# A change to a kernel

A Trainium2 kernel in raw Bass. Each change is traced through the code before it is run; then its result is given, and at the end why.

## The inputs

From the reference program:

~~~python
D_MODEL = 1024
BATCH = 1
SEQ = 256
DEPTH = 2
HEAD_DIM = 64
ATTN_SCALE = HEAD_DIM ** -0.5
SWA_HEADS = D_MODEL // 128
SWA_KV_HEADS = SWA_HEADS // 4
SWA_GROUP = SWA_HEADS // SWA_KV_HEADS
SWA_WINDOW = 128
SWA_BLOCK = 128
SC_WIDTH = D_MODEL // 2
SC_KSIZE = 3
MOBA_HEADS = D_MODEL // 128
MOBA_BLOCK = 256
MOBA_TOPK = 3
MOBA_QCHUNK = 32
N_ALIBI_HEADS = SWA_HEADS + MOBA_HEADS
FFN_HIDDEN = -(-8 * D_MODEL // (3 * 256)) * 256
ALPHA = (2 * DEPTH) ** 0.25
BETA = (8 * DEPTH) ** -0.25
LN_EPS = 1e-5
A_Q = SWA_HEADS * HEAD_DIM
A_KV = SWA_KV_HEADS * HEAD_DIM
C_QKV = MOBA_HEADS * HEAD_DIM
PROJ_SIZES = (A_Q, A_KV, A_KV,
              SC_WIDTH, SC_WIDTH, SC_WIDTH,
              C_QKV, C_QKV, C_QKV,
              D_MODEL, D_MODEL, D_MODEL)
PROJ_SPLITS = tuple(int(s) for s in np.cumsum(PROJ_SIZES)[:-1])
PROJ_WIDTH = int(sum(PROJ_SIZES))
GRID_W = 64
CTX_LEN = 256
N_MIXERS = 2
N_A_LAYERS = (DEPTH + 1) // 2
N_B_LAYERS = DEPTH // 2
CHUNK = 64
def setup_inputs(seed=0):
    out = dict(first_inputs(seed))
    for name, value in second_inputs(seed + 1).items():
        if name != "x":
            out[name + "_2"] = value
    return out
def setup_inputs(seed=0):
    import zlib
    import numpy as np
    out = dict(_drawn_inputs(seed))
    spreads = {}
    factors = {'attn_sinks': 8.0,
     'norm_mix_g_2': 5.526,
     'norm_ffn_g_2': 5.124,
     'final_norm_g_2': 2.714,
     'mlstm_conv_b_2': 8.0,
     'mlstm_igate_b_2': 8.0,
     'mlstm_head_norm_g_2': 8.0,
     'ret_group_norm_g_2': 8.0}
    for name, (base, spread) in spreads.items():
        noise = np.random.default_rng([zlib.crc32(name.encode()), seed]).standard_normal(out[name].shape)
        drawn = base * np.exp(spread * noise) if base else spread * noise
        out[name] = jnp.asarray(drawn.astype(out[name].dtype))
    for name, factor in factors.items():
        out[name] = (out[name] * factor).astype(out[name].dtype)
    return out
~~~

## The kernel

This version passes the check below. Parts that the changes do not touch are left out, as marked.

~~~python
import concourse.bass as bass
from concourse import mybir
from contextlib import ExitStack
F32 = mybir.dt.float32
U32 = mybir.dt.uint32
ALU = mybir.AluOpType
ACT = mybir.ActivationFunctionType
X_AXIS = mybir.AxisListType.X
P = 128
D = 1024
KT = D // P
SEQ = 256
TT = SEQ // P
DEPTH = 2
ALPHA = (2 * DEPTH) ** 0.25
# ... lines 16 to 21 left out
HALF = 512
HIDDEN = 2816
FFN_TILES = HIDDEN // P
RING = 6
PANEL = 4096
# ... lines 27 to 35 left out
class BankPlan:
    REL, EV, TICK, HOLD = "rel", "ev", "tick", "hold"
# ... lines 38 to 76 left out
    def full(self, stage, key, i=0):
        _, v, per, _, _ = self.units[stage, key]
        return i * per + v
    def free(self, stage, key, i=0):
        _, _, _, u, per = self.units[stage, key]
        return i * per + (u + 1)
    def emptied(self, stage, key, i=0):
# ... lines 84 to 87 left out
        self.eng, self.sem, self.n = eng, sem, 0
# ... lines 89 to 92 left out
def view(ap, *dims):
    names = "abcd"[:len(dims)]
    return ap.rearrange(f"p ({' '.join(names)}) -> p {' '.join(names)}", **dict(zip(names[1:], dims[1:])))
# ... lines 96 to 100 left out
SEVEN = (1, 6, 5, 2, 3, 7, 4)
# ... lines 102 to 105 left out
    banks = (("A", (5, 6)), ("B", (3, 7)), ("C", (1, 2)), ("D", (4,)))
# ... lines 107 to 128 left out
def out_steps(tiles):
    R, last, steps = BankPlan.REL, tiles[-1], []
# ... lines 131 to 141 left out
    banks = (("A", (5, 6)), ("B", (3, 7)), ("C", (1, 2)), ("D", (4,)))
    return [banks[n] for n in (2, 0, 1, 3)] if i == 0 else banks
def plan_second(banks):
    R = BankPlan.REL
# ... lines 146 to 154 left out
        for key in BESIDE0.get(h, ()):
# ... lines 156 to 172 left out
        for key in BESIDE1.get(h, ()):
# ... lines 174 to 191 left out
def plan_moe(banks, layer):
    R, EV = BankPlan.REL, BankPlan.EV
# ... lines 194 to 198 left out
    for kind, e in expert_steps():
        if kind in "guy" and besides(layer, kind, e):
            order += [BankPlan.TICK, (kind, e)]
        elif kind in "guy":
# ... lines 203 to 212 left out
def second_block(nc, ctx, banks, I, K, out, S):
    def sb(name, shape, dt=F32):
        return ctx.enter_context(nc.sbuf_tensor(name, shape, dt))
    def sem(name):
        return ctx.enter_context(nc.semaphore(name))
    ring, arena, ht, x, c, lnp, const, st = (S[n] for n in ("ring", "arena", "ht", "x", "c", "lnp", "const", "st"))
# ... lines 219 to 221 left out
    psum, pe_done, panel_in = S["psum"], S["pe_done"], S["panel_in"]
# ... lines 223 to 323 left out
    def sync(sp, load_panel):
# ... lines 325 to 331 left out
        def experts(layer):
# ... lines 333 to 339 left out
            for kind, e in rest[:3] + [("u", 1)] + rest[3:]:
# ... lines 341 to 353 left out
                for h in range(2):
# ... lines 355 to 357 left out
                    sp.dma_start(view(ring[:, slot, :], PANEL // D, D), rows[:, 4 * h:4 * h + 4, :]
                                 ).then_inc(panel_in[slot], 32)
# ... lines 360 to 375 left out
    def gpsimd(pool):
# ... lines 377 to 391 left out
        for h in range(HEADS):
            if h == 1:
                pool.wait_ge(pe_done, banks.full("mix0", ("aT",)))
# ... lines 395 to 397 left out
        pool.wait_ge(pe_done, banks.full("mix0", ("o", 1, 3)))
# ... lines 399 to 404 left out
        pool.wait_ge(pe_done, banks.full("mix1", ("hT", LAT, 3)))
        pool.dma_start(arena[:, 12288:14848], K["ret"]).then_inc(Q["ret_loaded"], 16)
        pool.dma_start(arena[:, 14848:15360], K["rope"]).then_inc(Q["ret_loaded"], 16)
        pool.wait_ge(pe_done, banks.full("mix1", ("g", 1, 3)))
        pool.dma_start(gb[:, LAT, :], mods_rows[1, 0:1, 0:D].to_broadcast([P, D])).then_inc(gb_in, 16)
        pool.wait_ge(pe_done, banks.full("exp1", ("g", 1)))
        pool.dma_start(c[:, 0, :], I["final_norm_g_2"].rearrange("(a d) -> a d", a=1).to_broadcast([P, D])
                       ).then_inc(Q["gain_loaded"], 16)
    def tensor(pe):
        mm, panel, state, transposes = nc.tensor.matmul, S["panel"], S["state"], S["transposes"]
        open_bank, wait_emptied = S["open_bank"], S["wait_emptied"]
# ... lines 416 to 424 left out
        def factors(c, k, slot, made_left, made_right):
            row = view(slot[:, 4 * (c in (2, 4)) + k, :], 2, 2, P)[:, :, 1 if c in (4, 7) else 0, :]
            left = made_left[c][:, k] if c in made_left else row
            a = SEQ * (c == 3)
            right = made_right[c][:, k, :] if c in made_right else hT[:, 4 * (c in (2, 3)) + k, a:a + SEQ]
            return left, right
        def project(stage, keys, slot, lhs):
            for t, key in keys:
                bank = open_bank(pe, stage, key)
                for k in range(KT):
                    last = mm(bank, lhs[:, k, P * t:P * t + P], slot[:, k, :], start=k == 0, stop=k == KT - 1)
                last.then_inc(pe_done, 1)
# ... lines 437 to 445 left out
        for i in range(4):
# ... lines 447 to 449 left out
            for name, two in unit_banks(i):
                bank = open_bank(pe, "mix0", ("qk", i, name))
                for j, c in enumerate(two):
# ... lines 453 to 456 left out
                    for k in range(4):
                        left, right = factors(c, k, slot, qk_left, qk_right)
# ... lines 459 to 462 left out
        bank = open_bank(pe, "mix0", ("gr",))
# ... lines 464 to 467 left out
        bank = open_bank(pe, "mix0", ("rb",))
# ... lines 469 to 476 left out
        def key_value(i):
# ... lines 478 to 480 left out
            for name, two in unit_banks(i):
                bank = open_bank(pe, "mix1", ("kv", i, name))
                for j, c in enumerate(two):
# ... lines 484 to 488 left out
                    for k in range(4):
                        left, right = factors(c, k, state["kv"], kv_left, kv_right)
# ... lines 491 to 507 left out
        bank = open_bank(pe, "mix0", ("rbb",))
# ... lines 509 to 511 left out
        bank = open_bank(pe, "mix0", ("aT",))
# ... lines 513 to 770 left out
    def scalar(act):
        step, full_bank, wait_emptied = S["astep"], S["full_bank"], S["wait_emptied"]
# ... lines 773 to 802 left out
        def take(stage, key, dst, func=ACT.Copy, part=None, scale=1.0, i=0):
            bank, freed = full_bank(act, stage, key, i)
            bank = bank if part is None else bank[:, 0:part]
            if len(dst.shape) == 3:
                bank = view(bank, dst.shape[1], dst.shape[2])
            A(dst, bank, func, scale=scale).then_inc(freed, 1)
# ... lines 809 to 823 left out
        act.wait_ge(S["x_ready"], TT * DEPTH + 1)
# ... lines 825 to 847 left out
        for kind, n, t in BEFORE0:
            gate_out(n, t)
        bank, freed = full_bank(act, "mix0", ("aT",))
# ... lines 851 to 854 left out
        for h in range(HEADS + 1):
            if h < HEADS:
                w = wbuf[h % 2]
                act.wait_ge(rows_in[h % 2], 16 * (h // 2 + 1))
                if h >= 2:
                    act.wait_ge(pe_done, banks.full("mix0", ("h", h - 2, 3)))
# ... lines 861 to 958 left out
        step(A(logg_t, logg_t, ACT.Exp, scale=-1.0))
# ... lines 960 to 964 left out
        act.wait_ge(pe_done, banks.full("mix1", ("kv", 5, "D")))
        def ret_gate(n, t):
            take("mix1", ("g", n, t), rg[:, t - 2, HALF * n:HALF * n + HALF], ACT.Silu)
        for h in range(HEADS + 1):
            if h < HEADS:
                if h >= 2:
                    act.wait_ge(pe_done, banks.full("mix1", ("o", h - 2)))
# ... lines 972 to 1003 left out
    def vector(dve):
        V = nc.vector
        step, full_bank, wait_emptied = S["vstep"], S["full_bank"], S["wait_emptied"]
        TS, STT, TTo = V.tensor_scalar, V.scalar_tensor_tensor, V.tensor_tensor
# ... lines 1008 to 1038 left out
        def diagonals(stage, layer, part, src):
            buf = gate_diag_of(stage)
            for m, (s, n) in enumerate((s, n) for s in src for n in range(2)):
                if m >= buf.shape[1]:
                    dve.wait_ge(pe_done, banks.full(stage, ("gbc", src[(m - 2) // 2], m % 2)))
# ... lines 1044 to 1046 left out
        def tiles_out(layer, src, tiles, gates):
# ... lines 1048 to 1050 left out
            for t in tiles:
# ... lines 1052 to 1055 left out
                for n in range(2):
# ... lines 1057 to 1059 left out
                    wait_emptied(dve, stage, ("wo", n, t))
# ... lines 1061 to 1094 left out
        def query_key_panel(n):
            n_panel = banks.stage_panels["mix0"][0] + n
            dve.wait_ge(panel_in[n_panel % RING], 32 * (n_panel // RING + 1))
            w = view(ring[:, n_panel % RING, :], KT, 2, 2, P)
            return [w[:, 4 * c:4 * c + 4, :, r, :] for c in range(2) for r in range(2)]
        b11, b12, b21, b22 = (hT[:, 4 * r:4 * r + 4, SEQ * c:SEQ * c + SEQ] for r in range(2) for c in range(2))
        a11, a21, a12, a22 = query_key_panel(0)
        TTo(qk_right[5], b12, b11, ALU.subtract).then_inc(Q["h0_sums_ready"], 1)
        TTo(qk_left[5], a21, a22, ALU.add).then_inc(Q["qk_sums_ready"], 1)
        dve.wait_ge(Q["h0_sums_ready"], 1)
        TTo(qk_right[6], b22, qk_right[5], ALU.subtract).then_inc(Q["h0_sums_ready"], 1)
        dve.wait_ge(Q["qk_sums_ready"], 1)
        TTo(qk_left[6], qk_left[5], a11, ALU.subtract).then_inc(Q["qk_sums_ready"], 1)
        dve.wait_ge(Q["qk_sums_ready"], 2)
        TTo(qk_left[3], a12, qk_left[6], ALU.subtract).then_inc(Q["qk_sums_ready"], 1)
        TTo(qk_right[7], b22, b12, ALU.subtract).then_inc(Q["h0_sums_ready"], 1)
        TTo(a21, a11, a21, ALU.subtract).then_inc(Q["qk_sums_ready"], 1)
        dve.wait_ge(Q["h0_sums_ready"], 2)
        TTo(qk_right[4], qk_right[6], b21, ALU.subtract).then_inc(Q["h0_sums_ready"], 1)
# ... lines 1114 to 1132 left out
        def second_sums():
            dve.wait_ge(pe_done, banks.full("mix0", ("qk", 1, "A")) + 1)
            a11, a21, a12, a22 = query_key_panel(1)
            TTo(qk_left[5], a21, a22, ALU.add).then_inc(Q["qk_sums_ready"], 1)
            dve.wait_ge(Q["qk_sums_ready"], 5)
            TTo(qk_left[6], qk_left[5], a11, ALU.subtract).then_inc(Q["qk_sums_ready"], 1)
            dve.wait_ge(Q["qk_sums_ready"], 6)
            TTo(qk_left[3], a12, qk_left[6], ALU.subtract).then_inc(Q["qk_sums_ready"], 1)
            TTo(a21, a11, a21, ALU.subtract).then_inc(Q["qk_sums_ready"], 1)
        def query_key_parts(i):
# ... lines 1143 to 1157 left out
            TTo(to[1][0], sum_167, part[4], ALU.subtract).then_inc(freed["D"], 1)
# ... lines 1159 to 1183 left out
        bank, freed = full_bank(dve, "mix0", ("gr",))
        TS(gate_rows, bank, gate_bias, None, ALU.add).then_inc(freed, 1)
        wait_emptied(dve, "mix0", ("gr",))
        bank, freed = full_bank(dve, "mix0", ("rb",))
# ... lines 1188 to 1191 left out
        STT(out=t_rows[64:128, :], in0=gate_rows[64:128, :], scalar=-1.0, in1=gate_rows[64:128, :], op0=ALU.mult,
            op1=ALU.max).then_inc(Q["abs_ready"], 1)
        step(V.memset(one_rows, 1.0))
        dve.wait_ge(Q["softplus_ready"], 1)
        step(STT(out=lf_rows[0:64, :], in0=gate_rows[64:128, :], scalar=0.0, in1=t_rows[64:128, :], op0=ALU.min,
                 op1=ALU.subtract))
# ... lines 1198 to 1206 left out
        step(STT(out=b_rows[0:64, :], in0=b_rows[0:64, :], scalar=-1.0, in1=lf_rows[0:64, :], op0=ALU.mult,
                 op1=ALU.subtract))
# ... lines 1209 to 1211 left out
        bank, freed = full_bank(dve, "mix0", ("rbb",))
# ... lines 1213 to 1304 left out
        def moe(layer):
# ... lines 1306 to 1320 left out
            TTo(lv, lv, spread(mx, EXPERTS), ALU.subtract).then_inc(Q["shift_ready"], 1)
# ... lines 1322 to 1443 left out
        def key_value_sums(n):
            n_panel = banks.stage_panels["mix1"][0] + 2 + n
            dve.wait_ge(panel_in[n_panel % RING], 32 * (n_panel // RING + 1))
            if n:
                dve.wait_ge(pe_done, banks.full("mix1", ("kv", 2 * n - 1, "A")) + 1)
            w = view(ring[:, n_panel % RING, :], KT, 2, 2, P)
            a11, a21, a12, a22 = (w[:, 4 * c:4 * c + 4, :, r, :] for c in range(2) for r in range(2))
            s1, s2, s4 = (kv_left[m] for m in (5, 6, 3))
            TTo(s1, a21, a22, ALU.add).then_inc(Q["kv_sums_ready"], 1)
            dve.wait_ge(Q["kv_sums_ready"], 4 * n + 1)
            TTo(s2, s1, a11, ALU.subtract).then_inc(Q["kv_sums_ready"], 1)
            dve.wait_ge(Q["kv_sums_ready"], 4 * n + 2)
            TTo(s4, a12, s2, ALU.subtract).then_inc(Q["kv_sums_ready"], 1)
            TTo(a21, a11, a21, ALU.subtract).then_inc(Q["kv_sums_ready"], 1)
        def key_value_parts(i):
# ... lines 1459 to 1472 left out
            TTo(kv_tile(i, 1, 0), sum_167, part[4], ALU.subtract).then_inc(freed["D"], 1)
# ... lines 1474 to 1478 left out
        b11, b12, b21, b22 = (hT[:, 4 * r:4 * r + 4, SEQ * c:SEQ * c + SEQ] for r in range(2) for c in range(2))
        for n, (out, in0, in1) in enumerate(((kv_right[5], b12, b11), (kv_right[6], b22, kv_right[5]),
                                             (kv_right[7], b22, b12), (kv_right[4], kv_right[6], b21))):
            TTo(out, in0, in1, ALU.subtract).then_inc(Q["hT_sums_ready"], 1)
# ... lines 1483 to 1485 left out
        STT(out=logg_t, in0=logg, scalar=-1.0, in1=logg, op0=ALU.mult, op1=ALU.max).then_inc(Q["logg_abs_ready"], 1)
# ... lines 1487 to 1504 left out
        STT(out=logg, in0=logg, scalar=0.0, in1=logg_t, op0=ALU.min, op1=ALU.subtract).then_inc(Q["logg_ready"], 1)
# ... lines 1506 to 1572 left out
        bank, freed = full_bank(dve, "mix1", ("yT", 3))
# ... lines 1574 to 1579 left out
        for t in range(TT):
            STT(out=x[:, t, :], in0=x[:, t, :], scalar=rs[:, 2 + t:3 + t], in1=c[:, 0, :], op0=ALU.mult,
                op1=ALU.mult).then_inc(Q["final_ready"], 1)
    return {"sync": sync, "gpsimd": gpsimd, "tensor": tensor, "scalar": scalar, "vector": vector}
def program(nc, I, K, out):
    banks = BankPlan()
    R, EV = BankPlan.REL, BankPlan.EV
# ... lines 1587 to 1590 left out
    def sevens(q, count=1):
        steps = []
        for n in range(q, q + count):
            for name, _ in product_banks(n):
                steps += [("sv", n, name)] + [BankPlan.TICK] * (name == "A")
            steps += [R]
        return steps
    def branch(kind):
        return [(f"m{kind}", m) for m in range(4)] + [R]
    layer = [(BankPlan.HOLD, BANKS - 1, ("adaG",))] + [("xT", t, m) for t in range(TT) for m in range(2)]
    layer += sevens(FIRST["b"]) + [("par",)] + sevens(FIRST["b"] + 1, 2)
    layer += [("aq", 0), ("aq", 1), R, ("ak",), ("av",), R, EV] + [("sa", h) for h in range(HEADS)]
    layer += sevens(FIRST["cq"]) + sevens(FIRST["ck"]) + [EV] + [("cv", 0), ("cv", 1), R] + [("sc", h) for h in range(HEADS)]
# ... lines 1604 to 1610 stand in the diff
        layer += {0: [("adaT", 0)], 1: [("adaT", 1)], 2: [("adaT", 2)], 6: [("adaG",), R], 8: [("adaGT",)]}.get(p, [])
    layer += [EV] * 4 + [("dn", c) for c in SEVEN] + [R]
# ... lines 1613 to 1619 stand in the diff
        plan_second(banks)
    w_in, w_out = I["w_in"], I["w_out"]
    ctx = ExitStack()
    with ctx:
        def sb(name, shape, dt=F32):
            return ctx.enter_context(nc.sbuf_tensor(name, shape, dt))
        def sem(name):
            return ctx.enter_context(nc.semaphore(name))
        ring = sb("ring", [P, RING, PANEL])
        arena = sb("arena", [P, 16384])
        ht = sb("ht", [P, 4096])
# ... lines 1631 to 1646 left out
        psum = ctx.enter_context(nc.psum_tensor("psum", [P, BANKS, HALF], F32))
# ... lines 1648 to 1653 left out
        gate_a = view(ht[:, 2048:4096], 8, SEQ)
# ... lines 1655 to 1661 left out
        ada_acc, ada_g = view(spare[:, :], 2, 2, HALF), arena[:, 8448:8704]
# ... lines 1663 to 1665 left out
        S_PLACES = [
            [ht[:, 2048:3072], ht[:, 3072:4096], c[:, 0, :]],
            [arena[:, 3072:4096], arena[:, 4096:5120], arena[:, 5120:6144]],
            [ht[:, 2048:3072], ht[:, 3072:4096], arena[:, 6912:7936]],
# ... lines 1670 to 1687 left out
        def tiles_of(q):
            if q < 3:
                four = bpart[:, q]
            elif q < 5:
                four = (cq, ck)[q - 3]
            elif q < FIRST["ff"]:
# ... lines 1694 to 1698 left out
                    ((0, 6656), (1, 6784), (2, 9472), (3, 6912), (10, 6656), (11, 6784))}
        hid_sums = view(arena[:, 9984:14208], 3, PAIRS, P)
        w_sums = [[view(spare[:, 0:1024], 2, HALF), view(spare[:, 1024:2048], 2, HALF), view(arena[:, 14208:15232], 2, HALF)],
# ... lines 1702 to 1708 stand in the diff
        par_rows, par2_rows = par_both[:, 0:128], par_both[:, 128:256]
        rmax, nmax, sums, recip, sink_e = (st[:, 16 * n:16 * n + 16] for n in range(5))
        nsink = st[:, 80:96]
# ... lines 1712 to 1716 left out
        panel_in = [sem(f"panel_in_{s}") for s in range(RING)]
        pe_done = sem("pe_done")
        bank_free = [sem(f"bank_free_{b}") for b in range(BANKS)]
        dve_step, act_step = sem("dve_step"), sem("act_step")
        x_loaded, const_loaded, par_loaded = sem("x_loaded"), sem("const_loaded"), sem("par_loaded")
        dist_loaded, par_rest_loaded = sem("dist_loaded"), sem("par_rest_loaded")
        const_rest_loaded = sem("const_rest_loaded")
        sinks_loaded, ln1_loaded, ln2_loaded = sem("sinks_loaded"), sem("ln1_loaded"), sem("ln2_loaded")
        x_ready, x1_ready, cT_ready = sem("x_ready"), sem("x1_ready"), sem("cT_ready")
        sinks_used, c_cols_ready = sem("sinks_used"), sem("c_cols_ready")
        yb_ready, merged_ready = sem("yb_ready"), sem("merged_ready")
        nmax_ready = {k: sem(f"nmax_{k}_ready") for k in "ac"}
        exp_ready = {k: sem(f"exp_{k}_ready") for k in "ac"}
        probs_ready = {k: sem(f"probs_{k}_ready") for k in "ac"}
        var_ready, std_ready = sem("var_ready"), sem("std_ready")
        out_stored, sil_ready = sem("out_stored"), sem("sil_ready")
# ... lines 1733 to 1738 stand in the diff
        ada_bias_loaded, ada_b_ready = sem("ada_bias_loaded"), sem("ada_b_ready")
        mods_saved, mods_ffn_loaded, ffn_par_loaded = sem("mods_saved"), sem("mods_ffn_loaded"), sem("ffn_par_loaded")
        S = dict(locals())
# ... lines 1742 to 1753 left out
        def open_bank(pe, stage, key, i=0):
            b = banks.bank(stage, key)
            pe.wait_ge(bank_free[b], banks.free(stage, key, i))
            return psum[:, b, :]
        def full_bank(eng, stage, key, i=0):
            eng.wait_ge(pe_done, banks.full(stage, key, i))
            b = banks.bank(stage, key)
            return psum[:, b, :], bank_free[b]
        def wait_emptied(eng, stage, key, i=0):
            eng.wait_ge(bank_free[banks.bank(stage, key)], banks.emptied(stage, key, i))
        S.update(open_bank=open_bank, full_bank=full_bank, wait_emptied=wait_emptied)
# ... lines 1765 to 1819 left out
        def _(sp):
            def load_panel(n, width, parts):
                if n >= RING:
                    first, _, _ = banks.release[n - RING]
                    sp.wait_ge(pe_done, first)
                slot = view(ring[:, n % RING, :], PANEL // width, width)
                for where, src in parts:
                    where = where if isinstance(where, tuple) else (slice(0, P), where)
                    sp.dma_start(slot[where], src).then_inc(panel_in[n % RING], 32 // len(parts))
# ... lines 1829 to 1836 left out
            else:
                sp.wait_ge(x_ready, 6)
# ... lines 1839 to 1841 left out
        def _(pool):
            for dst, at, src in par_parts[4:]:
                pool.dma_start(dst[at:at + src.shape[0], :], src).then_inc(par_rest_loaded, 16)
            for l in range(DEPTH):
                if l:
                    pool.wait_ge(sinks_used, l)
                pool.dma_start(sinks, I["attn_sinks"][l:l + 1, :].to_broadcast([P, HEADS])).then_inc(sinks_loaded, 16)
                if l == 0:
# ... lines 1850 to 1855 stand in the diff
                pool.dma_start(gain_ffn[:, l, :], I["norm_ffn_g_2"][l].rearrange("(p j) -> p j", p=P)).then_inc(ffn_par_loaded, 16)
                pool.wait_ge(probs_ready["c"], l + 1)
                for q in range(4):
# ... lines 1859 to 1871 left out
                pool.wait_ge(x1_ready, 2 * l + 2)
                for m, w in enumerate(("ln2_g", "ln2_b")):
                    pool.dma_start(lnp[:, m, :], I[w][l:l + 1, :].to_broadcast([P, D])).then_inc(ln2_loaded, 16)
                pool.wait_ge(pe_done, banks.full("layer", ("sv", SEVENS - 1, "D"), l))
# ... lines 1876 to 1879 left out
        def _(pe):
            mm = nc.tensor.matmul
            state = {"panel": banks.stage_panels["layer"][0]}
            def panel(i, width):
                n = state["panel"]
                state["panel"] += 1
                per = state.get("per", 0)
                pe.wait_ge(panel_in[n % RING], i * (32 * per // RING) + 32 * (n // RING + 1))
                return view(ring[:, n % RING, :], PANEL // width, width)
# ... lines 1889 to 1896 left out
            for l in range(DEPTH):
# ... lines 1898 to 1926 left out
                def factor_pair(q, c, k, u, slot):
                    w = slot[:, 4 * (c in (2, 4)) + k, SEQ * u:SEQ * u + SEQ]
                    left_made, right_made = left_sums(q), right_sums(q)
                    left = left_made[c][:, k, u, :] if c in left_made else w[:, P:SEQ] if c in (4, 7) else w[:, 0:P]
# ... lines 1931 to 1933 left out
                def seven_products(q):
                    slot = panel(l, HALF)
                    for name, two in product_banks(q):
                        bank = open_bank(pe, "layer", ("sv", q, name), l)
                        for j, c in enumerate(two):
# ... lines 1939 to 1944 left out
                            for u in range(2):
                                for k in range(4):
                                    left, right = factor_pair(q, c, k, u, slot)
# ... lines 1948 to 1995 left out
                def project(keys, slot, lhs, k_tiles=KT):
                    for t, key in enumerate(keys):
                        bank = open_bank(pe, "layer", key, l)
                        for k in range(k_tiles):
                            last = mm(bank, lhs[:, k, P * t:P * t + P], slot[:, k, :], start=k == 0, stop=k == k_tiles - 1)
                        last.then_inc(pe_done, 1)
# ... lines 2002 to 2031 left out
                project_T(("mb",), panel(l, D), yb, tiles=4, k_tiles=4)
# ... lines 2033 to 2036 left out
                project_T(("ma",), panel(l, D), ya, tiles=4, k_tiles=4)
# ... lines 2038 to 2041 left out
                wait_emptied(pe, "layer", ("cv", 1), l)
                attend_values("c", lambda r, g: 2 * r + g, zc, cv, lambda h: 64 * h)
                wait_emptied(pe, "layer", ("pvc", 3), l)
# ... lines 2045 to 2052 stand in the diff
                    bank = open_bank(pe, "layer", ("ada", p), l)
                    for k in range(KT):
                        for j in range(4):
# ... lines 2056 to 2061 left out
                transpose_x("x1T", x1_ready, 0)
                ada(0)
                ada(1)
                transpose_x("x1T", x1_ready, 1)
                ada(2)
                turned_x("x1T")
                for p in range(PAIRS):
# ... lines 2069 to 2073 left out
                    if p == 8:
                        wait_emptied(pe, "layer", ("adaG",), l)
                        transposes("layer", ("adaGT",), [ada_g[:, P * j:P * j + P] for j in range(2)], l)
                def factors(c, i, slot, sums):
                    a11, a12, a22 = hid[:, 2 * i, 0:P], hid[:, 2 * i + 1, 0:P], hid[:, 2 * i + 1, P:SEQ]
# ... lines 2079 to 2081 left out
                    b11, t1 = slot[:, 2 * r, 0:HALF], slot[:, 2 * r, HALF:D]
                    b21, b22 = slot[:, 2 * r + 1, 0:HALF], slot[:, 2 * r + 1, HALF:D]
                    t3, t2, t4 = (e[:, r, :] for e in sums)
                    return {1: (a11, b11), 2: (a12, b21), 3: (s4, b22), 4: (a22, t4), 5: (s1, t1), 6: (s2, t2),
                            7: (s3, t3)}[c]
                slots = [panel(l, D)]
                pe.wait_ge(hid_sums_ready, l * 2 + 1)
                down = {}
                for d in range(4):
# ... lines 2091 to 2093 left out
                    for c in SEVEN:
                        if d == 0:
                            down[c] = open_bank(pe, "layer", ("dn", c), l)
                        for i in (2 * d, 2 * d + 1):
                            left, right = factors(c, i, slots[d], w_sums[d % 3])
# ... lines 2099 to 2103 left out
                for c in SEVEN:
                    for i in range(8, PAIRS):
                        left, right = factors(c, i, slots[i // 2], w_sums[i // 2 % 3])
# ... lines 2107 to 2117 left out
        def _(act):
# ... lines 2119 to 2124 left out
            for l in range(DEPTH):
                def take(key, dst, func=ACT.Copy, part=None):
                    bank, freed = full_bank(act, "layer", key, l)
                    bank = bank if part is None else bank[:, 0:part]
                    if len(dst.shape) == 3:
                        bank = view(bank, dst.shape[1], dst.shape[2])
                    A(dst, bank, func).then_inc(freed, 1)
# ... lines 2132 to 2165 left out
                for m in range(2):
                    take(("aq", m), aq[:, 2 * m:2 * m + 2, :])
                take(("ak",), ak, part=SEQ)
                take(("av",), av, part=SEQ)
# ... lines 2170 to 2175 left out
                for t in range(TT):
                    take(("cv", t), cv[:, t, :])
# ... lines 2178 to 2191 left out
                sigmoid(10)
                def root(n, t):
                    act.wait_ge(var_ready, 4 * l + 2 * n + t + 1)
# ... lines 2195 to 2200 stand in the diff
                ada_out(0)
                ada_out(1)
# ... lines 2203 to 2217 stand in the diff
                    ada_out(p)
                root(1, 1)
                act.wait_ge(mods_saved, l * 64 + 64)
# ... lines 2221 to 2223 left out
        def _(dve):
# ... lines 2225 to 2227 left out
            TS, STT, TTo = V.tensor_scalar, V.scalar_tensor_tensor, V.tensor_tensor
# ... lines 2229 to 2235 left out
            for m in range(TT):
                V.memset(st[:, 240 + m:241 + m], 0.0).then_inc(x_ready, 1)
            dve.wait_ge(const_loaded, 16)
            for l in range(DEPTH):
                def weight_sums(q):
                    n_panel = SEVEN_PANELS[q]
                    dve.wait_ge(panel_in[n_panel % RING], l * (32 * LAYER_PANELS // RING) + 32 * (n_panel // RING + 1))
                    if q == FIRST["ga"]:
                        dve.wait_ge(pe_done, banks.full("layer", ("pta", 7), l))
                    elif q not in (0, FIRST["ff"]):
                        dve.wait_ge(pe_done, banks.full("layer", ("sv", q - 1, "A"), l) + 1)
                    w = view(ring[:, n_panel % RING, :], KT, 2, 2, P)
                    a11, a21, a12, a22 = (w[:, 4 * c:4 * c + 4, :, r, :] for c in range(2) for r in range(2))
# ... lines 2249 to 2251 left out
                    TTo(s1, a21, a22, ALU.add).then_inc(sums_ready, 1)
                    dve.wait_ge(sums_ready, at + 1)
                    TTo(s2, s1, a11, ALU.subtract).then_inc(sums_ready, 1)
                    dve.wait_ge(sums_ready, at + 2)
                    TTo(s4, a12, s2, ALU.subtract).then_inc(sums_ready, 1)
                    TTo(a21, a11, a21, ALU.subtract).then_inc(sums_ready, 1)
                def parts(q):
# ... lines 2259 to 2273 left out
                    TTo(to[:, :, 1, 0:P], sum_167, part[4], ALU.subtract).then_inc(freed["D"], 1)
                def quarters():
                    return [xT[:, 4 * r:4 * r + 4, P * c:P * c + P] for r in range(2) for c in range(2)]
                def input_sums():
# ... lines 2278 to 2280 left out
                    b11, b12, b21, b22 = quarters()
                    made = right_sums(0)
                    for n, (out, in0, in1) in enumerate(((made[5], b12, b11), (made[6], b22, made[5]), (made[7], b22, b12),
                                                         (made[4], made[6], b21))):
                        TTo(out, in0, in1, ALU.subtract).then_inc(x_sums_ready, 1)
                        dve.wait_ge(x_sums_ready, 8 * l + (n + 1))
                def ada_sums(i, k0, k1):
                    n_panel = ADA_PANELS[i]
                    dve.wait_ge(panel_in[n_panel % RING], l * (32 * LAYER_PANELS // RING) + 32 * (n_panel // RING + 1))
# ... lines 2290 to 2362 left out
                step(STT(out=nmax, in0=rmax, scalar=-SCALE, in1=nsink, op0=ALU.mult, op1=ALU.min))
                TTo(recip, nmax, nsink, ALU.subtract).then_inc(nmax_ready["a"], 1)
# ... lines 2365 to 2386 left out
                def merge(kind, gate, first=False):
                    for m in range(4):
                        bank, freed = full_bank(dve, "layer", (f"m{kind}", m), l)
                        dve.wait_ge(gate_ready, 6 * l + (FIRST[f"g{kind}"] - FIRST["gb"] + m // 2 + 1))
                        g, o = gate[:, 2 * m:2 * m + 2, :], merged[:, 2 * m:2 * m + 2, :]
                        TTo(o if first else g, g, view(bank, 2, SEQ), ALU.mult).then_inc(freed, 1)
                        wait_emptied(dve, "layer", (f"m{kind}", m), l)
                        if not first:
                            ins = TTo(o, o, g, ALU.add)
                            if kind == "c" and m == 3:
                                ins.then_inc(merged_ready, 1)
                            else:
                                step(ins)
                merge("b", gate_bc, first=True)
                ada_sums(3, 0, 4)
                weight_sums(8)
# ... lines 2403 to 2413 left out
                def ada_biased():
                    wait_emptied(dve, "layer", ("adaG",), l)
                    dve.wait_ge(ada_bias_loaded, l * 64 + 64)
                    for q in range(4):
                        r = slice(32 * q, 32 * q + 6)
                        TTo(ada_b[r, :], ada_g[r, :], ada_bias[r, :], ALU.add).then_inc(ada_b_ready, 1)
                def ada_columns():
                    bank, freed = full_bank(dve, "layer", ("adaGT",), l)
                    for n in range(2):
                        for h in range(2):
                            q = 2 * n + h
                            rows = view(bank[:, 0:SEQ], 2, P)[:, :, 32 * q:32 * q + 6].rearrange("p j a -> p a j")
# ... lines 2426 to 2439 stand in the diff
                def layer_norm(n, t, loaded, done):
                    V.memset(st[:, 255:256], 0.0)
                    step(V.bn_aggr(mv[:, t, :], bst[:, t, :, :]))
                    TS(rstd[:, t:t + 1], mv[:, t, 1:2], LN_EPS, None, ALU.add).then_inc(var_ready, 1)
                    dve.wait_ge(loaded, l * 32 + 32)
                    step(STT(out=x[:, t, :], in0=x[:, t, :], scalar=mv[:, t, 0:1], in1=lnp[:, 0, :], op0=ALU.subtract,
                             op1=ALU.mult))
                    dve.wait_ge(std_ready, 4 * l + 2 * n + t + 1)
# ... lines 2448 to 2463 stand in the diff
                    V.tensor_copy(mods_now[:, 4 * p:4 * p + 4, :], view(bank[:, 0:P], 4, 32)[:, :, 0:2]).then_inc(freed, 1)
                def x_sums_made():
# ... lines 2466 to 2468 left out
                    b11, b12, b21, b22 = quarters()
                    made = right_sums(FIRST["ff"])
                    for n, (out, in0, in1) in enumerate(((made[7], b22, b12), (b12, b12, b11), (made[6], b22, b12),
                                                         (made[4], made[6], b21))):
                        TTo(out, in0, in1, ALU.subtract).then_inc(x_sums_ready, 1)
# ... lines 2474 to 2477 left out
                def turned(a, b):
                    h4 = hid.rearrange("p (i c) n -> p i c n", c=2)[:, a:b]
                    a11, a21, a12, a22 = (h4[:, :, c, P * r:P * r + P] for c in range(2) for r in range(2))
                    s1, s2, s4 = (hid_sums[:, m, a:b, :] for m in range(3))
                    step(TTo(s1, a21, a22, ALU.add))
                    step(TTo(s2, s1, a11, ALU.subtract))
                    TTo(a21, a11, a21, ALU.subtract)
                    TTo(s4, a12, s2, ALU.subtract).then_inc(hid_sums_ready, 1)
                def down_sums(d):
                    n_panel = DOWN_PANEL + d
                    dve.wait_ge(panel_in[n_panel % RING], l * (32 * LAYER_PANELS // RING) + 32 * (n_panel // RING + 1))
# ... lines 2489 to 2491 left out
                    w4 = view(ring[:, n_panel % RING, :], 2, 2, D)[:, 0:n]
                    b11, b12, b21, b22 = (w4[:, :, c, HALF * m:HALF * m + HALF] for c in range(2) for m in range(2))
                    t3, t2, t4 = (e[:, 0:n, :] for e in w_sums[d % 3])
                    TTo(t3, b22, b12, ALU.subtract)
                    step(TTo(b12, b12, b11, ALU.subtract))
                    step(TTo(t2, b22, b12, ALU.subtract))
                    TTo(t4, b21, t2, ALU.subtract).then_inc(w_sums_ready, 1)
                def down_full(d):
                    first, per, _ = banks.release[DOWN_PANEL + d]
# ... lines 2501 to 2519 left out
                dve.wait_ge(pe_done, banks.full("layer", ("sv", SEVENS - 1, "D"), l))
# ... lines 2521 to 2536 left out
                for t in range(TT):
                    ins = STT(out=ctx_rs[:, t:t + 1], in0=mv[:, t, 0:1], scalar=mv[:, t, 0:1], in1=mv[:, t, 1:2],
                              op0=ALU.mult, op1=ALU.add)
                step(ins)
# ... lines 2541 to 2575 stand in the diff
                for p in (3, 10, 11):
                    wait_emptied(dve, "layer", ("adaT", p), l)
            if second:
# ... lines 2579 to 2623 left out
    arrays, I, K = {}, {}, {}
# ... lines 2625 to 2627 left out
        I[name] = nc.dram_tensor(f"in_{name}", a.shape, mybir.dt.from_np(a.dtype), kind="ExternalInput").ap()
# ... lines 2629 to 2635 left out
~~~

## The check

Each version is built for the chip and then run in the instruction-level simulator with its race detector on. The run must end, and the outputs must be finite and agree with the reference within bounds. A version can fail by a data race, a semaphore race, a deadlock, NaN or inf, wrong values, a read of memory that it has not written, or a refusal by the build. The simulator fills memory that was never written with NaN and refuses most reads of bytes that still belong to an earlier tile. The race detector takes semaphore waits and drains, with what follows from them, as order. Queue order serves between TensorE's matmuls and transposes, except in the row-tile case below; on another engine it does not order a compute instruction's write after an earlier compute instruction's read, whatever the distance. It also counts as data races, when nothing orders them, two engines on one PSUM bank and 32-partition quadrant, reads included; two matmuls from different row tiles of one tiling mode into one bank and quadrant; and two Pool instructions in which different Q7 cores both read or both write the same 16 partitions, the cores being counted from each operand's start partition. A wait on an engine's compute instruction covers its earlier compute instructions. Most reads of SBUF or PSUM bytes last written under another tensor's name are refused, padding included.

## Change 1, to the kernel above

~~~diff
--- before.py
+++ after.py
@@ -1604,7 +1604,7 @@
     layer += sevens(FIRST["gb"], 2) + attend("a") + branch("b") + [EV]
     layer += sevens(FIRST["ga"], 2) + branch("a") + [EV]
     layer += sevens(FIRST["gc"], 2) + attend("c") + branch("c") + [EV]
-    layer += [("wo", 0, 0), ("wo", 0, 1), R, ("wo", 1, 0), ("wo", 1, 1), R]
+    layer += [("wo", c) for c in SEVEN] + [R, R]
     layer += [("x1T", 0, 0), ("x1T", 0, 1), ("ada", 0), R, ("ada", 1), R, ("x1T", 1, 0), ("x1T", 1, 1), ("ada", 2), R]
     for p in range(PAIRS):
         layer += sevens(FIRST["ff"] + p)
@@ -1613,7 +1613,7 @@
     layer += [R, ("ada", 3), R, ("ada", 10), R, ("ada", 11), R, ("adaT", 3), ("adaT", 10), ("adaT", 11)]
     banks.plan("layer", layer, DEPTH)
     LAYER_PANELS = banks.stage_panels["layer"][1]
-    ADA_PANELS, DOWN_PANEL = (5, 8, 13, 17, 21, 34), 39
+    ADA_PANELS, OUT_PANEL, DOWN_PANEL = (5, 8, 13, 17, 21, 34), 22, 39
     SEVEN_PANELS = (0, 1, 2, 6, 7, 10, 11, 14, 15, 18, 19, 27, 28, 29, 30, 31, 32, 33, 35, 36, 37, 38)
     assert LAYER_PANELS % RING == 0
     if not BLOCK1_ONLY:
@@ -1702,7 +1702,9 @@
                   [view(ht[:, 1024 * m:1024 * m + 1024], 2, HALF) for m in range(3)],
                   [view(arena[:, 6912 + 1024 * m:7936 + 1024 * m], 2, HALF) for m in range(3)]]
         part_1, part_12 = arena[:, 5632:6144], arena[:, 6144:6656]
-        part_5 = ht[:, 3072:3584]
+        part_5 = [arena[:, 4608:5120], ht[:, 3072:3584]]
+        out_left = {5: view(arena[:, 3072:3584], 4, P), 6: view(arena[:, 3584:4096], 4, P), 3: view(arena[:, 4096:4608], 4, P)}
+        out_right = {6: view(ht[:, 2048:4096], 4, HALF), 7: view(arena[:, 10752:12800], 4, HALF), 4: view(arena[:, 0:2048], 4, HALF)}
         xT = view(ht[:, 0:2048], KT, SEQ)
         merged = c[:, :, :].rearrange("p t (k s) -> p (t k) s", s=SEQ)
         par_both = sb("par_both", [P, 256])
@@ -1733,6 +1735,7 @@
         ada_step, ada_ready = sem("ada_step"), sem("ada_ready")
         x_sums_ready, sums_ready, first_ready = sem("x_sums_ready"), sem("sums_ready"), sem("first_ready")
         gate_ready = sem("gate_ready")
+        out_left_ready, out_right_ready = sem("out_left_ready"), sem("out_right_ready")
         hid_sums_ready, w_sums_ready = sem("hid_sums_ready"), sem("w_sums_ready")
         ctx_loaded, ctx_ms_ready = sem("ctx_loaded"), sem("ctx_ms_ready")
         ctx_rms_ready, ctx_inv_ready = sem("ctx_rms_ready"), sem("ctx_inv_ready")
@@ -1850,6 +1853,22 @@
                     pool.wait_ge(panel_in[0], 32)
                     pool.dma_start(arena[:, 15360:16128], K["dist"]).then_inc(dist_loaded, 16)
                     pool.dma_start(const[:, 128:904], K["const"][:, 128:904]).then_inc(const_rest_loaded, 16)
+                for n_panel in (OUT_PANEL, OUT_PANEL + 1):
+                    pool.wait_ge(panel_in[n_panel % RING], l * (32 * LAYER_PANELS // RING) + 32 * (n_panel // RING + 1))
+                w1, w2 = (view(ring[:, n % RING, :], KT, HALF) for n in (OUT_PANEL, OUT_PANEL + 1))
+                b11, b21, b12, b22 = w1[:, 0:4, :], w1[:, 4:8, :], w2[:, 0:4, :], w2[:, 4:8, :]
+                sub = nc.gpsimd.tensor_tensor
+                pool.wait_ge(pe_done, banks.full("layer", ("ma", 3), l))
+                sub(out_right[7], b22, b12, ALU.subtract).then_inc(out_right_ready, 1)
+                pool.wait_ge(out_right_ready, 4 * l + 1)
+                sub(b12, b12, b11, ALU.subtract).then_inc(out_right_ready, 1)
+                pool.wait_ge(out_right_ready, 4 * l + 2)
+                for m in range(4):
+                    wait_emptied(pool, "layer", ("ma", m), l)
+                sub(out_right[6], b22, b12, ALU.subtract).then_inc(out_right_ready, 1)
+                pool.wait_ge(out_right_ready, 4 * l + 3)
+                pool.wait_ge(pe_done, banks.full("layer", ("ptc", 7), l))
+                sub(out_right[4], b21, out_right[6], ALU.subtract).then_inc(out_right_ready, 1)
                 pool.wait_ge(pe_done, banks.full("layer", ("sv", FIRST["ff"] - 1, "D"), l))
                 for m, w in enumerate(("ln1_g", "ln1_b")):
                     pool.dma_start(lnp[:, m, :], I[w][l:l + 1, :].to_broadcast([P, D])).then_inc(ln1_loaded, 16)
@@ -2045,8 +2064,20 @@
                 project_T(("mc",), panel(l, D), yc, tiles=4, k_tiles=4)
                 ada_rows_of(4)
                 pe.wait_ge(merged_ready, l + 1)
-                for n in range(2):
-                    project([("wo", n, 0), ("wo", n, 1)], panel(l, HALF), merged)
+                b1, b2 = panel(l, HALF), panel(l, HALF)
+                for c in SEVEN:
+                    bank = open_bank(pe, "layer", ("wo", c), l)
+                    if c in (5, 6, 3, 7):
+                        pe.wait_ge(out_left_ready, 4 * l + {5: 1, 6: 2, 3: 3, 7: 4}[c])
+                    if c in (7, 5, 6, 4):
+                        pe.wait_ge(out_right_ready, 4 * l + {7: 1, 5: 2, 6: 3, 4: 4}[c])
+                    for k in range(4):
+                        a = P * (c in (4, 7))
+                        left = out_left[c][:, k, :] if c in out_left else merged[:, 4 * (c in (2, 4)) + k, a:a + P]
+                        whole = b2 if c in (3, 5) else b1
+                        right = out_right[c][:, k, :] if c in out_right else whole[:, 4 * (c in (2, 3)) + k, :]
+                        last = mm(bank, left, right, start=k == 0, stop=k == 3)
+                    last.then_inc(pe_done, 1)
                 pe.wait_ge(cT_ready, l + 1)
                 def ada(p):
                     slot = panel(l, HALF)
@@ -2195,6 +2226,8 @@
                     A(rstd[:, t:t + 1], rstd[:, t:t + 1], ACT.Sqrt).then_inc(std_ready, 1)
                 def ada_out(p):
                     take(("ada", p), ada_rows[p], part=P)
+                for c, part in ((1, part_1), (5, part_5[0])):
+                    take(("wo", c), part, part=HALF)
                 root(0, 0)
                 take_x("x1T", 0)
                 root(0, 1)
@@ -2203,15 +2236,15 @@
                 take_x("x1T", 1)
                 ada_out(2)
                 for p in range(PAIRS):
+                    if p == 7:
+                        take(("adaG",), ada_g, part=SEQ)
                     first_product(FIRST["ff"] + p)
                     for name in "ABCD":
                         wait_emptied(act, "layer", ("sv", FIRST["ff"] + p, name), l)
                     A(ff[:, 0], ff[:, 0], ACT.Silu).then_inc(sil_ready, 1)
-                    if p == 7:
-                        take(("adaG",), ada_g, part=SEQ)
                 act.wait_ge(ctx_ms_ready, l + 1)
                 A(st[:, 4:6], st[:, 4:6], ACT.Sqrt).then_inc(ctx_rms_ready, 1)
-                for n, part in ((1, part_1), (5, part_5)):
+                for n, part in ((1, part_1), (5, part_5[1])):
                     take(("dn", n), part, part=HALF)
                 root(1, 0)
                 for p in (3, 10, 11):
@@ -2426,14 +2459,24 @@
                             ins = V.tensor_copy(view(mods_now[:, 16:40, n], 6, 2, 2)[:, :, h, :], rows)
                     ins.then_inc(freed, 1)
                     wait_emptied(dve, "layer", ("adaGT",), l)
-                def add_residual(keys):
-                    for key in keys:
-                        bank, freed = full_bank(dve, "layer", key, l)
-                        t, n = (key[2], key[1]) if key[0] == "wo" else key[1:]
-                        xs = x[:, t, HALF * n:HALF * n + HALF]
-                        STT(out=xs, in0=xs, scalar=ALPHA, in1=bank, op0=ALU.mult, op1=ALU.add).then_inc(freed, 1)
-                    for key in keys:
+                dve.wait_ge(merged_ready, l + 1)
+                a11, a21, a12, a22 = (merged[:, 4 * n:4 * n + 4, P * r:P * r + P] for n in range(2) for r in range(2))
+                TTo(out_left[5], a21, a22, ALU.add).then_inc(out_left_ready, 1)
+                dve.wait_ge(out_left_ready, 4 * l + 1)
+                TTo(out_left[6], out_left[5], a11, ALU.subtract).then_inc(out_left_ready, 1)
+                dve.wait_ge(out_left_ready, 4 * l + 2)
+                TTo(out_left[3], a12, out_left[6], ALU.subtract).then_inc(out_left_ready, 1)
+                TTo(a21, a11, a21, ALU.subtract).then_inc(out_left_ready, 1)
+                x00, x01, x10, x11 = (x[:, t, HALF * n:HALF * n + HALF] for t in range(TT) for n in range(2))
+                def scaled(xs, part):
+                    step(STT(out=xs, in0=xs, scalar=ALPHA, in1=part, op0=ALU.mult, op1=ALU.add))
+                def plus(key, out, xs, last=True):
+                    bank, freed = full_bank(dve, "layer", key, l)
+                    if last:
+                        TTo(out, xs, bank, ALU.add).then_inc(freed, 1)
                         wait_emptied(dve, "layer", key, l)
+                    else:
+                        step(TTo(out, xs, bank, ALU.add))
                 def stats(t, halves):
                     for m in halves:
                         step(V.bn_stats(bst[:, t, m, :], x[:, t, HALF * m:HALF * m + HALF]))
@@ -2448,16 +2491,30 @@
                     step(V.reciprocal(rstd[:, t:t + 1], rstd[:, t:t + 1]))
                     STT(out=x[:, t, :], in0=x[:, t, :], scalar=rstd[:, t:t + 1], in1=lnp[:, 1, :], op0=ALU.mult,
                         op1=ALU.add).then_inc(done, 1)
-                add_residual([("wo", 0, 0), ("wo", 0, 1)])
-                for t in range(TT):
-                    stats(t, (0,))
+                def first_half(kind):
+                    wait_emptied(dve, "layer", (kind, 1), l)
+                    scaled(x00, part_1)
+                    plus((kind, 6), part_12, part_1)
+                    for xs in (x01, x10, x11):
+                        scaled(xs, part_12)
+                def second_half(kind, n, loaded, done):
+                    wait_emptied(dve, "layer", (kind, 5), l)
+                    for xs in (x01, x11):
+                        step(TTo(xs, xs, part_5[n], ALU.add))
+                    plus((kind, 2), x00, x00)
+                    stats(0, (0,))
+                    plus((kind, 3), x01, x01)
+                    stats(0, (1,))
+                    layer_norm(n, 0, loaded, done)
+                    plus((kind, 7), x11, x11, last=False)
+                    stats(1, (1,))
+                    plus((kind, 7), x10, x10)
+                    plus((kind, 4), x10, x10)
+                    stats(1, (0,))
+                    layer_norm(n, 1, loaded, done)
+                first_half("wo")
                 weight_sums(FIRST["ff"])
-                add_residual([("wo", 1, 0)])
-                stats(0, (1,))
-                layer_norm(0, 0, ln1_loaded, x1_ready)
-                add_residual([("wo", 1, 1)])
-                stats(1, (1,))
-                layer_norm(0, 1, ln1_loaded, x1_ready)
+                second_half("wo", 0, ln1_loaded, x1_ready)
                 dve.wait_ge(x1_ready, 2 * l + 2)
                 def mods_out(p):
                     bank, freed = full_bank(dve, "layer", ("adaT", p), l)
@@ -2541,35 +2598,8 @@
                 TS(ctx_rs, ctx_rs, RMS_EPS, None, ALU.add).then_inc(ctx_ms_ready, 1)
                 dve.wait_ge(ctx_rms_ready, l + 1)
                 V.reciprocal(ctx_rs, ctx_rs).then_inc(ctx_inv_ready, 1)
-                x00, x01, x10, x11 = (x[:, t, HALF * n:HALF * n + HALF] for t in range(TT) for n in range(2))
-                def scaled(xs, part):
-                    step(STT(out=xs, in0=xs, scalar=ALPHA, in1=part, op0=ALU.mult, op1=ALU.add))
-                def plus(out, xs, c, last=True):
-                    bank, freed = full_bank(dve, "layer", ("dn", c), l)
-                    if last:
-                        TTo(out, xs, bank, ALU.add).then_inc(freed, 1)
-                        wait_emptied(dve, "layer", ("dn", c), l)
-                    else:
-                        step(TTo(out, xs, bank, ALU.add))
-                wait_emptied(dve, "layer", ("dn", 1), l)
-                scaled(x00, part_1)
-                plus(part_12, part_1, 6)
-                for xs in (x01, x10, x11):
-                    scaled(xs, part_12)
-                wait_emptied(dve, "layer", ("dn", 5), l)
-                for xs in (x01, x11):
-                    step(TTo(xs, xs, part_5, ALU.add))
-                plus(x00, x00, 2)
-                stats(0, (0,))
-                plus(x01, x01, 3)
-                stats(0, (1,))
-                layer_norm(1, 0, ln2_loaded, x_ready)
-                plus(x11, x11, 7, last=False)
-                stats(1, (1,))
-                plus(x10, x10, 7)
-                plus(x10, x10, 4)
-                stats(1, (0,))
-                layer_norm(1, 1, ln2_loaded, x_ready)
+                first_half("dn")
+                second_half("dn", 1, ln2_loaded, x_ready)
                 dve.wait_ge(x_ready, 2 * l + 4)
                 for p in (3, 10, 11):
                     mods_out(p)
~~~

### Trace

1. Hunks in order.
- Plan: four ("wo", n, t) units become seven ("wo", c) units, then two releases.
- OUT_PANEL = 22.
- part_5 becomes two places: arena 4608:5120 and ht 3072:3584. out_left lies in arena 3072:4608. out_right[6] is ht 2048:4096, [7] is arena 10752:12800, [4] is arena 0:2048.
- Two new semaphores, out_left_ready and out_right_ready.
- Pool: four subtractions per layer over ring slots of panels 22 and 23.
- TensorE: seven products from merged, out_left, out_right and both panels.
- ScalarE: takes wo 1 and 5; the adaG take moves before first_product of p == 7; dn uses part_5[1].
- VectorE: left sums, then first_half and second_half for both "wo" and "dn", with weight_sums(FIRST["ff"]) between the halves for "wo".

2. Do the factors give the right product? Left: S1 = a21+a22, S2 = S1-a11, S4 = a12-S2, and a21 becomes S3 = a11-a21. Right: T3 = b22-b12, T1 = b12-b11 in place, T2 = b22-T1, T4 = b21-T2. On TensorE, c=7 takes merged[:, k, 128:256] = S3; c=4 takes merged[:, 4+k, 128:256] = a22; c=5 takes b2[:, k] = T1; c=3 takes b2[:, 4+k] = b22; c=2 takes a12 with b1[:, 4+k] = b21. The outputs are x00 = P1+P2, x01 = P1+P6+P5+P3, x10 = P1+P6+P7+P4, x11 = P1+P6+P7+P5, each with ALPHA*x applied once. This is the correct form with T4 negated, so values close.

3. Shapes: 512 columns view as (4,128), 2048 as (4,512). Each product is 128x512 fp32, one bank. Pool operands are all SBUF, so GPSIMD's lack of PSUM access is respected. All Pool operands start at partition 0, so each core keeps its own 16 partitions.

4. Panels and ring. Panel 22 uses slot 4 and panel 23 slot 5. Each wait is 32*(3+1) = 128 for l=0, and 256 more for l=1 with 48 panels a layer. Can panel 28 overwrite slot 4 early? The plan places both releases after the seventh product. c=4 waits for out_right_ready 4l+4, after every Pool read of the ring. This closes.

5. Semaphore counts. Pool at l=0 waits 1, 2, 3 between its own increments 1 to 4; at l=1 it waits 5, 6, 7. TensorE order is 1,6,5,2,3,7,4: c=6 waits left 2 and right 3, c=5 left 1 and right 2, c=3 left 3, c=7 left 4 and right 1, c=4 right 4. The VectorE in-place write of a21 follows `dve.wait_ge(out_left_ready, 4 * l + 2)`, so S1's read of a21 is complete. Counts close.

6. Banks. Seven products need seven banks while adaG is held on bank 7. Banks 1 and 5 are freed once by ScalarE; 6, 2, 3, 4 once by VectorE; 7 is read twice by VectorE, with `last=False` first, and freed once. Can the adaG bank deadlock? It becomes reusable after p == 6, so p == 7 products may open it. The take now precedes first_product at p == 7, so ScalarE empties it before waiting for those products. This closes; the earlier tenant of arena 8448:8704 is not printed.

7. ScalarE part_1 and part_5[0] are read by VectorE after wait_emptied(kind, 1) and (kind, 5). The next ScalarE writes there come after root(0, 0), whose var_ready increment follows first_half on VectorE. This closes.

8. Pool's write of out_right[6] against the old contents of ht 2048:4096. The region is gate_a. merge runs, for each m, `TTo(... g, g, view(bank...), ALU.mult).then_inc(freed, 1)`, then wait_emptied, then `TTo(o, o, g, ALU.add)`, which reads g. Pool's guard is `for m in range(4): wait_emptied(pool, "layer", ("ma", m), l)`. For m=0..2 a later multiply's increment covers the add. For m=3 the freed increment belongs to the multiply; the add reading gate_a[:, 6:8, :] = ht 3584:4096 comes after it and its step is not awaited by Pool. Does another Pool wait cover it? pe_done at ("ma", 3) precedes the multiply. Panel 22 needs panel 16's release, the "ma" panel. Panel 23 needs panel 17's, the ada rows panel, whose wait on VectorE is left out, as is the merge("a") call. Unless that hidden wait happens to follow the add, a VectorE read and a Pool write of the same bytes are unordered.

9. Second reader of the same region. Pool's last subtraction `sub(out_right[4], b21, out_right[6], ...)` reads ht 2048:4096 and signals count 4. VectorE runs first_half("wo"), waiting only for wo 1 emptied and wo 6 full. TensorE had awaited right count 3 for c=6, not 4. VectorE then runs weight_sums(FIRST["ff"]), and `elif q not in (0, FIRST["ff"])` gives it no pe_done wait there. Its panel 27 waits only for panel 21. Where do its sums land? The selecting line is left out. The old order ran it while wo 1 still read merged, which rules out the S_PLACES entry with c[:, 0, :]. The third entry is ht 2048:4096 plus arena 6912, which would race with Pool's read. The second is arena 3072:6144, which holds out_left[5] and [3], still to be read by TensorE. Both visible alternatives conflict; entries in the unprinted lines could avoid it. Moving part_5 off ht 3072:3584 for "wo" fits sums living in ht.

10. Other new regions. out_left is written after merged_ready, after "mc" was multiplied. out_right[7] waits for ma 3, and out_right[4] for ptc 7; their former tenants are only partly printed. Pool's later loads (ln1, gain, ada bias) are delayed only until ptc 7 and are needed after that, so no cycle is visible.

11. Weighing. Arithmetic, counts, banks and releases close. Two overlaps on ht 2048:4096 remain: the m=3 add of merge("a") against Pool's T2 write, met first, and Pool's T4 read against the first ff weight sums. Each depends in part on a line left out, yet no printed wait orders either. The forecast is a data race, with moderate confidence.

Verdict before the run: it fails with a data race (chance of passing: 40 in 100).

### Result

The version failed with a data race.

~~~text
RaceCondition: Single-core race (core 0)
WRITE(ht) without proper synchronization with prior op READ(ht) which is DVE instruction #253, but this WRITE is only synchronized with DVE instructions through #252.
Prior Instruction I-14303 : DVE TensorTensor wait:S[bank_free_5]>=13 out=[dt.float32@c_set+1536:[[2048, 128], [1, 512]]] in=[dt.float32@c_set+1536:[[2048, 128], [1, 512]], dt.float32@ht_set+3584:[[4096, 128], [1, 512]]] op=AluOpType.add  update:S[dve_step]++1
Current Instruction I-804 :  PL TensorTensor wait:S[bank_free_5]>=13 out=[dt.float32@ht_set+2048:[[4096, 128], [1, 2048]]] in=[dt.float32@ring_set+22528:[[24576, 128], [1, 2048]], dt.float32@ring_set+20480:[[24576, 128], [1, 2048]]] op=AluOpType.subtract  update:S[out_right_ready]++1
~~~

## Trying a fix

Step 8 found it: DVE #253, the m=3 `TTo(o, o, g, ALU.add)`, reads ht 3584:4096, while Pool's T2 write of ht 2048:4096 waits only for the multiply's `bank_free_5` count 13. `merged_ready` covers every add. Step 9's T4 read likely needs VectorE to await `out_right_ready`.

~~~diff
--- before.py
+++ after.py
@@ -1864,6 +1864,5 @@
                 sub(b12, b12, b11, ALU.subtract).then_inc(out_right_ready, 1)
                 pool.wait_ge(out_right_ready, 4 * l + 2)
-                for m in range(4):
-                    wait_emptied(pool, "layer", ("ma", m), l)
+                pool.wait_ge(merged_ready, l + 1)
                 sub(out_right[6], b22, b12, ALU.subtract).then_inc(out_right_ready, 1)
                 pool.wait_ge(out_right_ready, 4 * l + 3)
@@ -2514,4 +2513,5 @@
                     layer_norm(n, 1, loaded, done)
                 first_half("wo")
+                dve.wait_ge(out_right_ready, 4 * l + 4)
                 weight_sums(FIRST["ff"])
                 second_half("wo", 0, ln1_loaded, x1_ready)
~~~

TensorE already relies on `merged_ready` for the finished sum, so all gate reads precede T2. No increment is added, and T4's wait for ptc 7 is met before wo 6, so the new VectorE wait closes no visible cycle. The remaining risk is a hidden tenant of arena 0:2048, 3072:5120 or 10752:12800, or a left-out Pool load needed before the merge ends. The two waits outweigh it moderately. Chance of passing: 66 in 100.

The patched version passed the check.

The run confirms that the reported race is gone; the patched version was not run on a chip. The patch cures it but orders more than needed: `merged_ready` comes only after merge("c"), so T2, T4 and Pool's later loads lose their overlap with that branch. The VectorE wait before `weight_sums(FIRST["ff"])` rests on a left-out line that places the sums. No run tested it alone, so its need is not proven.

## Why change 1 failed

A wait on an engine's compute instruction covers that engine's earlier compute instructions, never a later one. The freed increment sits on the multiply, so a wait for it says nothing of the add that follows. Before the change no Pool subtraction wrote this region. Within `merge`, VectorE waits for the same count to order its add after its own multiply, and for that the count is enough.

A chip could be harmed. The architecture page of the Trainium skill says that engines run in parallel and synchronize only through semaphores. Here Pool could overwrite gate values before the add reads them. Actual timing on a chip: not run.

The trace in hindsight. Step 8 decided it, and the message settles what that step left open: no left-out panel wait covered the add. Step 9 stays likely only: it rests on the left-out line that places the sums, and the failing run stopped before it. The patched version adds a VectorE wait there, so Pool's last read comes before those sums wherever they land. Recounted: 48 panels give 32*48/6 = 256; panels 22 and 23 wait for 128; both hold. Steps 6 and 10 left earlier tenants unchecked, and the patched version's pass showed no fault there.

To carry over. When another engine reuses a buffer and is guarded by a bank-freed semaphore, check whether the freeing instruction is really the last reader of that buffer. A later instruction may read it again, and then some other wait has to order that read before the reuse.
